# A change to a kernel

A Trainium2 kernel in Tile. Each change is traced through the code before it is run; then its result is given, and at the end why.

## The reference

~~~python
import numpy as np
def setup_inputs():
    batch, n_q_heads, n_kv_heads, seq, head_dim = (8, 8, 2, 1024, 64)
    return {'q': np.random.randn(batch, n_q_heads, seq, head_dim).astype(np.float32) * 0.1, 'k': np.random.randn(batch, n_kv_heads, seq, head_dim).astype(np.float32) * 0.1, 'v': np.random.randn(batch, n_kv_heads, seq, head_dim).astype(np.float32) * 0.1}
def reference(q: np.ndarray, k: np.ndarray, v: np.ndarray) -> np.ndarray:
    n_q_heads = q.shape[1]
    n_kv_heads = k.shape[1]
    heads_per_group = n_q_heads // n_kv_heads
    head_dim = q.shape[-1]
    scale = 1.0 / np.sqrt(head_dim)
    output = np.zeros_like(q)
    for g in range(n_kv_heads):
        q_start = g * heads_per_group
        q_end = q_start + heads_per_group
        q_group = q[:, q_start:q_end, :, :].copy()
        k_group = k[:, g:g + 1, :, :].copy()
        v_group = v[:, g:g + 1, :, :].copy()
        scores = scale * np.matmul(q_group, k_group.transpose(0, 1, 3, 2))
        scores_max = np.max(scores, axis=-1, keepdims=True)
        attn = np.exp(scores - scores_max)
        attn = attn / (np.sum(attn, axis=-1, keepdims=True) + 1e-08)
        output[:, q_start:q_end, :, :] = np.matmul(attn, v_group)
    return output.astype(np.float32)
import numpy as _np_drawn
_drawn = setup_inputs
def setup_inputs():
    _np_drawn.random.seed(158817809)
    return _drawn()
~~~

## The kernel

This version passes the check below.

~~~python
import math
from contextlib import ExitStack
import concourse.bass as bass
import concourse.tile as tile
from concourse import bass_utils, mybir
from concourse._compat import with_exitstack
M_PAIR = 240
M_SWITCH = 120
M_PV = 41
M_ACT = 920
M_SEM = 190
M_DP = 1210
M_D4 = 0.26
M_D2 = 0.52
M_DFIX = 70
M_NORM1 = 200
M_NORM2 = 690
M_START = 9000
class Plan:
    def __init__(self, njobs, ndve, look, nslots, burst, pieces):
        self.njobs = njobs
        self.ndve = ndve
        self.look = look
        self.nslots = nslots
        self.burst = burst
        self.ev = []
        self.pieces = pieces
        self.run()
    def seq(self):
        out = []
        for r in range(-self.look, self.njobs):
            a = []
            if r >= 0:
                a = [(r, c, "A") for c in range(8 - self.ndve(r))]
            d = []
            if r + self.look < self.njobs:
                j = r + self.look
                d = [(j, c, "D") for c in range(8 - self.ndve(j), 8)]
            if not a:
                out += d
                continue
            n = len(a) + len(d)
            k = 0
            for i in range(n):
                if d and k < len(d) and (i + 0.5) * len(d) >= (k + 0.5) * n:
                    out.append(d[k])
                    k += 1
                else:
                    out.append(a.pop(0))
            assert not a and k == len(d)
        return out
    def run(self):
        INF = float("inf")
        order = self.seq()
        npairs = len(order)
        score_done = {}
        slot_free = [M_START] * npairs
        p_ready = {}
        tPE = M_START
        mode = None
        tA = tD = M_START
        nxt = 0
        ia = 0
        aq = [i for i in range(npairs) if order[i][2] == "A"]
        dq = [i for i in range(npairs) if order[i][2] == "D"]
        ndve = {j: sum(1 for o in order if o[0] == j and o[2] == "D") for j in range(self.njobs)}
        ddone = {j: 0 for j in range(self.njobs)}
        dps = 0
        chains = []
        norms = []
        released = {}
        pv_job = 0
        pv_idx = 0
        out_free = M_START
        NPV = 64
        while True:
            progress = True
            while progress:
                progress = False
                if ia < len(aq) and aq[ia] in score_done:
                    i = aq[ia]
                    s = max(tA, score_done[i] + M_SEM)
                    if s <= tPE + 3000:
                        j, c, _ = order[i]
                        self.ev.append((s, "act", i, j, c))
                        tA = s + M_ACT
                        released[i] = tA + M_SEM
                        p_ready[(j, c)] = tA + M_SEM
                        ia += 1
                        progress = True
                cands = []
                if dps < len(dq) and dq[dps] in score_done:
                    i = dq[dps]
                    cands.append((max(tD, score_done[i] + M_SEM), 0, "pass", i))
                if norms:
                    cands.append((max(tD, norms[0][1]), 1, "norm", None))
                if chains:
                    cands.append((max(tD, chains[0][2]), 2, "chain", None))
                if cands:
                    s0 = min(x[0] for x in cands)
                    cands = [x for x in cands if x[0] <= s0 + 1]
                    cands.sort(key=lambda x: x[1])
                    s, _, kind, i = cands[0]
                    if s <= tPE:
                        progress = True
                        if kind == "pass":
                            j, c, _ = order[i]
                            self.ev.append((s, "dpass", i, j, c))
                            tD = s + M_DP
                            released[i] = tD + M_SEM
                            dps += 1
                            ddone[j] += 1
                            if ddone[j] == ndve[j]:
                                chains.append([j, 0, tD])
                        elif kind == "norm":
                            j = norms.pop(0)[0]
                            self.ev.append((s, "norm", None, j, None))
                            tD = s + M_NORM1 + M_NORM2
                            out_free = tD + M_SEM
                        else:
                            ch = chains[0]
                            j, st, _ = ch
                            cols = 1024 * ndve[j]
                            d = cols * (M_D4 if st < 2 else M_D2) + M_DFIX
                            self.ev.append((s, "dstep", st, j, None))
                            tD = s + d
                            ch[1] += 1
                            ch[2] = tD
                            if st == 3:
                                chains.pop(0)
                                for c in range(8 - ndve[j], 8):
                                    p_ready[(j, c)] = tD + M_SEM
            if nxt >= npairs and pv_job >= self.njobs:
                if not norms and not chains and ia == len(aq):
                    break
                tPE += 200
                continue
            def free_at(i):
                if i < self.nslots:
                    return M_START
                return released.get(i - self.nslots, INF)
            nfree = 0
            while nfree < self.burst and nxt + nfree < npairs and free_at(nxt + nfree) <= tPE + nfree * M_PAIR + 60:
                nfree += 1
            pv_ok = False
            if pv_job < self.njobs:
                if pv_idx == 0:
                    pv_ok = all(p_ready.get((pv_job, c), INF) <= tPE for c in range(8)) and out_free <= tPE
                else:
                    pv_ok = True
            left = npairs - nxt
            starving = tA - tPE < 700
            if nfree >= min(self.burst, left) > 0 or (nfree > 0 and (starving or not pv_ok)):
                if mode != "s":
                    tPE += M_SWITCH
                    mode = "s"
                for k in range(nfree):
                    j, c, e = order[nxt]
                    s = max(tPE, free_at(nxt))
                    self.ev.append((s, "score", nxt, j, c))
                    tPE = s + M_PAIR
                    score_done[nxt] = tPE
                    nxt += 1
            elif pv_ok:
                if mode != "v":
                    tPE += M_SWITCH
                    mode = "v"
                n = self.pieces
                self.ev.append((tPE, "pv", (pv_idx, pv_idx + n), pv_job, None))
                tPE += n * M_PV
                pv_idx += n
                if pv_idx == NPV:
                    norms.append((pv_job, tPE + M_SEM))
                    out_free = INF
                    pv_job += 1
                    pv_idx = 0
            else:
                tPE += 20
        self.end = max(tPE, tA, tD)
        self.tA, self.tD = tA, tD
        self.ev.sort(key=lambda e: e[0])
@with_exitstack
def kernel_body(
    ctx: ExitStack,
    tc: tile.TileContext,
    q: bass.AP,
    k: bass.AP,
    v: bass.AP,
    out: bass.AP,
):
    nc = tc.nc
    FP32 = mybir.dt.float32
    BF16 = mybir.dt.bfloat16
    U16 = mybir.dt.uint16
    AF = mybir.ActivationFunctionType
    ALU = mybir.AluOpType
    B, H, S, D = q.shape
    G = k.shape[1]
    HPG = H // G
    NC = S // 128
    HS = S // 2
    NJ = B * H
    scale = 1.0 / math.sqrt(D)
    EXP_A = scale * 128.0 / math.log(2.0)
    EXP_B = 127.0 * 128.0 + 0.2471
    EXP_K = 0.00256126
    EXP_R = 131.6199
    NSLOT = 3
    LOOK = 2
    QAHEAD = 5
    def ndve(j):
        return 2 if j % 3 else 1
    dram = ctx.enter_context(tc.tile_pool(name="dram", bufs=1, space=bass.MemoryType.DRAM))
    kvp = ctx.enter_context(tc.tile_pool(name="kvp", bufs=1))
    qp = ctx.enter_context(tc.tile_pool(name="qp", bufs=QAHEAD + 4))
    pp = ctx.enter_context(tc.tile_pool(name="pp", bufs=26))
    yp = ctx.enter_context(tc.tile_pool(name="yp", bufs=5))
    tp = ctx.enter_context(tc.tile_pool(name="tp", bufs=2))
    op = ctx.enter_context(tc.tile_pool(name="op", bufs=4))
    rp = ctx.enter_context(tc.tile_pool(name="rp", bufs=4))
    spsum = ctx.enter_context(tc.tile_pool(name="spsum", bufs=NSLOT, space=bass.MemoryType.PSUM))
    opsum = ctx.enter_context(tc.tile_pool(name="opsum", bufs=1, space=bass.MemoryType.PSUM))
    ctx.enter_context(tc.manual_schedule())
    va = kvp.tile([128, B * G, NC, D + 1], BF16, name="va")
    nc.vector.memset(va[:, :, :, D : D + 1], 1.0)
    kt = [[kvp.tile([128, 2, HS], BF16, name=f"kt{b}_{g}") for g in range(G)] for b in range(B)]
    qt = {}
    qd = {}
    def cast_q(j):
        b, h = divmod(j, H)
        t = dram.tile([HS, 2 * D], BF16, name=f"qd{j}")
        nc.gpsimd.dma_start(
            out=t.rearrange("(a x) d -> a (x d)", x=4),
            in_=q[b, h].rearrange("(a x) d -> a (x d)", x=8),
        )
        qd[j] = t
    kd = {}
    def cast_k(b, g):
        t = dram.tile([HS, 2 * D], BF16, name=f"kd{b}_{g}")
        nc.gpsimd.dma_start(
            out=t.rearrange("(a x) d -> a (x d)", x=4),
            in_=k[b, g].rearrange("(a x) d -> a (x d)", x=8),
        )
        kd[(b, g)] = t
    def cast_v(b, g):
        for par in range(2):
            nc.gpsimd.dma_start(
                out=va[:, b * G + g, par * (NC // 2) : (par + 1) * (NC // 2), 0:D],
                in_=v[b, g].rearrange("(c p two) d -> two p c d", p=128, two=2)[par],
            )
    def turn_k(b, g):
        t = kt[b][g]
        nc.sync.dma_start_transpose(out=t[:, 0:1, :], in_=kd[(b, g)])
        nc.sync.dma_start(out=t[D : 2 * D, 1, :], in_=t[0:D, 0, :])
        nc.sync.dma_start(out=t[0:D, 1, :], in_=t[D : 2 * D, 0, :])
    def turn_q(j):
        t = qp.tile([128, 1, HS], BF16, name="qt")
        nc.sync.dma_start_transpose(out=t, in_=qd[j])
        qt[j] = t
    plan = Plan(NJ, ndve, LOOK, NSLOT, 2, 8)
    def cast_for(j):
        b, h = divmod(j, H)
        if h % HPG == 0:
            cast_k(b, h // HPG)
        cast_q(j)
        if h % HPG == 0:
            cast_v(b, h // HPG)
    def turn_for(j):
        b, h = divmod(j, H)
        if h % HPG == 0:
            turn_k(b, h // HPG)
        turn_q(j)
    CAST_AHEAD = 8
    TURN_AHEAD = QAHEAD
    for j in range(CAST_AHEAD):
        cast_for(j)
    for j in range(TURN_AHEAD):
        turn_for(j)
    sps = {}
    pt = {}
    yt = {}
    ut = {}
    vt = {}
    ops = {}
    begun = set()
    def begin(j):
        if j in begun:
            return
        begun.add(j)
        if j + CAST_AHEAD < NJ:
            cast_for(j + CAST_AHEAD)
        if j + TURN_AHEAD < NJ:
            turn_for(j + TURN_AHEAD)
    def p_of(j, c):
        n = ndve(j)
        if c >= 8 - n:
            return yt[j].bitcast(BF16)[:, c - (8 - n), :, :]
        return pt[(j, c)]
    for _, kind, x, j, c in plan.ev:
        if kind == "score":
            b, h = divmod(j, H)
            t = kt[b][h // HPG]
            sp = spsum.tile([128, 2, HS], FP32, name="sp")
            sps[(j, c)] = sp
            par, cc = divmod(c, NC // 2)
            for half in range(2):
                lo = half * D
                slot = 0 if par == half else 1
                nc.tensor.matmul(
                    sp[:, half, :],
                    lhsT=t[lo : lo + D, slot, cc * 128 : (cc + 1) * 128],
                    rhs=qt[j][lo : lo + D, 0, :],
                    start=True,
                    stop=True,
                )
        elif kind == "act":
            p = pp.tile([128, 2, HS], BF16, name="pt")
            pt[(j, c)] = p
            nc.scalar.activation(out=p, in_=sps.pop((j, c)), func=AF.Exp, scale=scale)
            if c == 0:
                begin(j)
        elif kind == "dpass":
            n = ndve(j)
            if j not in yt:
                yt[j] = yp.tile([128, 2, 2, HS], U16, name="yt")
            nc.vector.tensor_scalar(
                out=yt[j][:, c - (8 - n), :, :], in0=sps.pop((j, c)),
                scalar1=EXP_A, scalar2=EXP_B, op0=ALU.mult, op1=ALU.add,
            )
        elif kind == "dstep":
            n = ndve(j)
            y = yt[j][:, 0:n, :, :]
            if x == 0:
                ut[j] = tp.tile([128, 2, 2, HS], U16, name="ut")
                nc.vector.tensor_scalar(
                    out=ut[j][:, 0:n], in0=y, scalar1=127, scalar2=None, op0=ALU.bitwise_and
                )
            elif x == 1:
                vt[j] = tp.tile([128, 2, 2, HS], BF16, name="vt")
                nc.vector.tensor_scalar(
                    out=vt[j][:, 0:n], in0=ut[j][:, 0:n], scalar1=-EXP_R, scalar2=EXP_K,
                    op0=ALU.add, op1=ALU.mult,
                )
            elif x == 2:
                nc.vector.tensor_tensor(
                    out=vt[j][:, 0:n], in0=ut[j][:, 0:n], in1=vt[j][:, 0:n], op=ALU.mult
                )
            else:
                nc.vector.tensor_tensor(out=y, in0=y, in1=vt[j][:, 0:n], op=ALU.add)
        elif kind == "pv":
            b, h = divmod(j, H)
            if x[0] == 0:
                ops[j] = opsum.tile([128, 2, 512], FP32, name="ops")
            for i in range(*x):
                par, r = divmod(i, 32)
                qs, ci = divmod(r, 8)
                nc.tensor.matmul(
                    ops[j][:, par, qs * (D + 1) : (qs + 1) * (D + 1)],
                    lhsT=p_of(j, ci)[:, par, qs * 128 : (qs + 1) * 128],
                    rhs=va[:, b * G + h // HPG, ci, :],
                    start=(ci == 0),
                    stop=(ci == 7),
                )
        else:
            b, h = divmod(j, H)
            o = ops.pop(j)[:, :, 0 : 4 * (D + 1)].rearrange("p a (s d) -> p a s d", d=D + 1)
            rec = rp.tile([128, 2, 4], FP32, name="rec")
            nc.vector.reciprocal(out=rec, in_=o[:, :, :, D])
            ost = op.tile([128, 4, 2, D], FP32, name="ost")
            nc.vector.tensor_tensor(
                out=ost.rearrange("p s a d -> p a s d"),
                in0=o[:, :, :, 0:D],
                in1=rec.unsqueeze(3).to_broadcast([128, 2, 4, D]),
                op=ALU.mult,
            )
            nc.sync.dma_start(
                out=out[b, h].rearrange("(s p two) d -> p s two d", p=128, two=2),
                in_=ost,
            )
            for cc in range(8):
                pt.pop((j, cc), None)
            yt.pop(j, None)
_INS = ['q', 'k', 'v']
_OUTS = [((8, 8, 1024, 64), 'float32')]
def kernel(**inputs):
    import numpy as _np
    import concourse.bacc as _bacc
    import concourse.tile as _tile
    from concourse import mybir as _mybir
    from concourse.bass_utils import run_bass_kernel_spmd as _run
    nc = _bacc.Bacc("TRN2", target_bir_lowering=False, num_devices=1)
    arrays, args = {}, []
    for name in _INS:
        a = _np.ascontiguousarray(inputs[name])
        if a.dtype.kind in "iu":
            a = a.astype(_np.int64)
        arrays[f"in_{name}_dram"] = a
        args.append(nc.dram_tensor(f"in_{name}_dram", a.shape, _mybir.dt.from_np(a.dtype), kind="ExternalInput").ap())
    for i, (shape, dtype) in enumerate(_OUTS):
        dt = _mybir.dt.from_np(_np.dtype(dtype))
        args.append(nc.dram_tensor(f"out_{i}_dram", shape, dt, kind="ExternalOutput").ap())
    with _tile.TileContext(nc) as tc:
        kernel_body(tc, *args)
    r = _run(nc, [arrays], core_ids=[0])
    got = tuple(r.results[0][f"out_{i}_dram"] for i in range(len(_OUTS)))
    return got[0]
~~~

## The check

Each version is built for the chip and then run in the instruction-level simulator with its race detector on. The run must end, and the outputs must be finite and agree with the reference within bounds. A version can fail by a data race, a semaphore race, a deadlock, NaN or inf, wrong values, a read of memory that it has not written, or a refusal by the build. The simulator fills memory that was never written with NaN and refuses most reads of bytes that still belong to an earlier tile. Tile gives a tile its slot at its first write; tiles of one tag take their slots in the order in which the code first writes them, while other ready work may be reordered; a deadlock over slots is found when the kernel is built. The race detector takes semaphore waits and drains, with what follows from them, as order. Queue order serves between TensorE's matmuls and transposes, except in the row-tile case below; on another engine it does not order a compute instruction's write after an earlier compute instruction's read, whatever the distance. It also counts as data races, when nothing orders them, two engines on one PSUM bank and 32-partition quadrant, reads included; two matmuls from different row tiles of one tiling mode into one bank and quadrant; and two Pool instructions in which different Q7 cores both read or both write the same 16 partitions, the cores being counted from each operand's start partition. A wait on an engine's compute instruction covers its earlier compute instructions. Most reads of SBUF or PSUM bytes last written under another tensor's name are refused, padding included.

## Change 1, to the kernel above

~~~diff
--- before.py
+++ after.py
@@ -4,180 +4,212 @@
 import concourse.tile as tile
 from concourse import bass_utils, mybir
 from concourse._compat import with_exitstack
-M_PAIR = 240
-M_SWITCH = 120
-M_PV = 41
-M_ACT = 920
+M_START = 9500
+M_QSTEP = 1300
+M_PAIR = 225
+M_SWITCH = 50
+M_PV = 40
+M_ACT = 931
 M_SEM = 190
-M_DP = 1210
+M_DP = 1245
 M_D4 = 0.26
 M_D2 = 0.52
-M_DFIX = 70
-M_NORM1 = 200
-M_NORM2 = 690
-M_START = 9000
+M_DFIX = 185
+M_GV = 0.84
+M_GFIX = 120
+M_GDMA = 700
+M_DLAT = 6000
+M_NORM = 390
+M_NORMS = 70
+INF = float("inf")
+PB = 7
+NPIECE = 8
 class Plan:
-    def __init__(self, njobs, ndve, look, nslots, burst, pieces):
-        self.njobs = njobs
-        self.ndve = ndve
+    def __init__(self, njobs, look, nchain, mxd, npt, nyt):
+        self.nj = njobs
         self.look = look
-        self.nslots = nslots
-        self.burst = burst
+        self.nchain = nchain
+        self.mxd = mxd
+        self.npt = npt
+        self.nyt = nyt
         self.ev = []
-        self.pieces = pieces
         self.run()
-    def seq(self):
-        out = []
-        for r in range(-self.look, self.njobs):
-            a = []
-            if r >= 0:
-                a = [(r, c, "A") for c in range(8 - self.ndve(r))]
-            d = []
-            if r + self.look < self.njobs:
-                j = r + self.look
-                d = [(j, c, "D") for c in range(8 - self.ndve(j), 8)]
-            if not a:
-                out += d
+    def run(self):
+        nj = self.nj
+        ev = self.ev
+        todo = [list(range(8)) for _ in range(nj)]
+        dcount = [0] * nj
+        qready = [M_START + M_QSTEP * j for j in range(nj)]
+        slot_free = [M_START] * 3
+        aq, dq = [], []
+        p_ready = [[INF] * 8 for _ in range(nj)]
+        tP = tA = tD = tG = M_START
+        mode = None
+        open_chain = []
+        chains = []
+        gq = []
+        norms = []
+        out_free = [M_START, M_START]
+        pc = 0
+        npc = nj * NPIECE
+        nch = 0
+        used_p = used_y = 0
+        a_of = [0] * nj
+        ch_left = {}
+        def ja():
+            for j in range(nj):
+                if todo[j]:
+                    return j
+            return nj
+        def pick_d():
+            a = ja()
+            lo = a + min(self.look, 1 + a)
+            for j in range(lo, nj):
+                if todo[j] and dcount[j] < self.mxd and qready[j] <= tP:
+                    return j
+                if j > lo + 2:
+                    break
+            if lo >= nj - 1:
+                for j in range(nj - 1, a + 1, -1):
+                    if todo[j] and dcount[j] < self.mxd:
+                        return j
+            return None
+        while True:
+            t = min(tP, tA, tD, tG)
+            if pc >= npc and not norms:
+                break
+            if tA == t:
+                if aq and aq[0][0] <= t:
+                    _, s, j, c = aq.pop(0)
+                    ev.append((t, "act", s, j, c))
+                    tA = t + M_ACT
+                    slot_free[s] = tA + M_SEM
+                    p_ready[j][c] = tA + M_SEM
+                else:
+                    tA = t + 10
                 continue
-            n = len(a) + len(d)
-            k = 0
-            for i in range(n):
-                if d and k < len(d) and (i + 0.5) * len(d) >= (k + 0.5) * n:
-                    out.append(d[k])
-                    k += 1
+            if tD == t:
+                done = False
+                if dq and dq[0][0] <= t:
+                    _, s, j, c = dq.pop(0)
+                    if not open_chain:
+                        nch += 1
+                        used_y += 1
+                        ch_left[nch - 1] = set()
+                    ch_left[nch - 1].add(j)
+                    k = len(open_chain)
+                    open_chain.append((j, c))
+                    ev.append((t, "dpass", s, (nch - 1, k), (j, c)))
+                    tD = t + M_DP
+                    slot_free[s] = tD + M_SEM
+                    a = ja()
+                    want = self.nchain if 3 < a < nj - 6 else 2
+                    if len(open_chain) >= want:
+                        chains.append(dict(id=nch - 1, pairs=open_chain, step=0, ready=tD))
+                        open_chain = []
+                    done = True
+                elif norms and norms[0][0] <= t:
+                    _, lo, hi = norms.pop(0)
+                    ev.append((t, "norm", (lo, hi), None, None))
+                    tD = t + M_NORM + M_NORMS * (hi - lo)
+                    out_free[lo // PB % 2] = tD + M_SEM
+                    done = True
                 else:
-                    out.append(a.pop(0))
-            assert not a and k == len(d)
-        return out
-    def run(self):
-        INF = float("inf")
-        order = self.seq()
-        npairs = len(order)
-        score_done = {}
-        slot_free = [M_START] * npairs
-        p_ready = {}
-        tPE = M_START
-        mode = None
-        tA = tD = M_START
-        nxt = 0
-        ia = 0
-        aq = [i for i in range(npairs) if order[i][2] == "A"]
-        dq = [i for i in range(npairs) if order[i][2] == "D"]
-        ndve = {j: sum(1 for o in order if o[0] == j and o[2] == "D") for j in range(self.njobs)}
-        ddone = {j: 0 for j in range(self.njobs)}
-        dps = 0
-        chains = []
-        norms = []
-        released = {}
-        pv_job = 0
-        pv_idx = 0
-        out_free = M_START
-        NPV = 64
-        while True:
-            progress = True
-            while progress:
-                progress = False
-                if ia < len(aq) and aq[ia] in score_done:
-                    i = aq[ia]
-                    s = max(tA, score_done[i] + M_SEM)
-                    if s <= tPE + 3000:
-                        j, c, _ = order[i]
-                        self.ev.append((s, "act", i, j, c))
-                        tA = s + M_ACT
-                        released[i] = tA + M_SEM
-                        p_ready[(j, c)] = tA + M_SEM
-                        ia += 1
-                        progress = True
-                cands = []
-                if dps < len(dq) and dq[dps] in score_done:
-                    i = dq[dps]
-                    cands.append((max(tD, score_done[i] + M_SEM), 0, "pass", i))
-                if norms:
-                    cands.append((max(tD, norms[0][1]), 1, "norm", None))
-                if chains:
-                    cands.append((max(tD, chains[0][2]), 2, "chain", None))
-                if cands:
-                    s0 = min(x[0] for x in cands)
-                    cands = [x for x in cands if x[0] <= s0 + 1]
-                    cands.sort(key=lambda x: x[1])
-                    s, _, kind, i = cands[0]
-                    if s <= tPE:
-                        progress = True
-                        if kind == "pass":
-                            j, c, _ = order[i]
-                            self.ev.append((s, "dpass", i, j, c))
-                            tD = s + M_DP
-                            released[i] = tD + M_SEM
-                            dps += 1
-                            ddone[j] += 1
-                            if ddone[j] == ndve[j]:
-                                chains.append([j, 0, tD])
-                        elif kind == "norm":
-                            j = norms.pop(0)[0]
-                            self.ev.append((s, "norm", None, j, None))
-                            tD = s + M_NORM1 + M_NORM2
-                            out_free = tD + M_SEM
-                        else:
-                            ch = chains[0]
-                            j, st, _ = ch
-                            cols = 1024 * ndve[j]
-                            d = cols * (M_D4 if st < 2 else M_D2) + M_DFIX
-                            self.ev.append((s, "dstep", st, j, None))
-                            tD = s + d
-                            ch[1] += 1
-                            ch[2] = tD
-                            if st == 3:
-                                chains.pop(0)
-                                for c in range(8 - ndve[j], 8):
-                                    p_ready[(j, c)] = tD + M_SEM
-            if nxt >= npairs and pv_job >= self.njobs:
-                if not norms and not chains and ia == len(aq):
-                    break
-                tPE += 200
+                    for ch in chains:
+                        if ch["ready"] <= t:
+                            cols = 1024 * len(ch["pairs"])
+                            st = ch["step"]
+                            ev.append((t, "dstep", st, ch["id"], len(ch["pairs"])))
+                            tD = t + M_DFIX + cols * (M_D4 if st == 0 else M_D2)
+                            ch["step"] += 1
+                            ch["ready"] = INF
+                            gq.append((tD + M_SEM, st, ch))
+                            if st == 1:
+                                chains.remove(ch)
+                            done = True
+                            break
+                if not done:
+                    if open_chain and not dq and ja() >= nj - 2:
+                        chains.append(dict(id=nch - 1, pairs=open_chain, step=0, ready=t))
+                        open_chain = []
+                    tD = t + 10
                 continue
-            def free_at(i):
-                if i < self.nslots:
-                    return M_START
-                return released.get(i - self.nslots, INF)
-            nfree = 0
-            while nfree < self.burst and nxt + nfree < npairs and free_at(nxt + nfree) <= tPE + nfree * M_PAIR + 60:
-                nfree += 1
+            if tG == t:
+                rdy = [x for x in gq if x[0] <= t]
+                if rdy:
+                    x = min(rdy, key=lambda y: (y[1] == 1, y[0]))
+                    gq.remove(x)
+                    _, st, ch = x
+                    cols = 1024 * len(ch["pairs"])
+                    if st == 0:
+                        ev.append((t, "gv", None, ch["id"], len(ch["pairs"])))
+                        tG = t + M_GFIX + cols * M_GV
+                        ch["ready"] = tG + M_SEM
+                    else:
+                        ev.append((t, "gadd", None, ch["id"], len(ch["pairs"])))
+                        tG = t + M_GDMA
+                        for j, c in ch["pairs"]:
+                            p_ready[j][c] = tG + M_DLAT
+                else:
+                    tG = t + 10
+                continue
+            a = ja()
+            free = [s for s in range(3) if slot_free[s] <= t + 30]
             pv_ok = False
-            if pv_job < self.njobs:
-                if pv_idx == 0:
-                    pv_ok = all(p_ready.get((pv_job, c), INF) <= tPE for c in range(8)) and out_free <= tPE
+            if pc < npc:
+                pv_ok = max(p_ready[pc // NPIECE]) <= t and out_free[pc // PB % 2] <= t
+            pick = None
+            if free:
+                runway = tA - t + M_ACT * len(aq)
+                dj = None
+                if not dq and len(chains) <= 2 and tD - t <= 450:
+                    if open_chain or used_y < self.nyt:
+                        dj = pick_d()
+                can_a = a < nj and len(aq) < 2 and qready[a] <= t and used_p < self.npt
+                if dj is not None and (aq or len(free) > 1 or not can_a):
+                    if runway > 500 or not can_a:
+                        pick = ("D", dj)
+                if pick is None and can_a:
+                    if len(free) > 1 or runway < 750 or not pv_ok or mode == "s":
+                        pick = ("A", a)
+            if pick:
+                if mode != "s":
+                    tP += M_SWITCH
+                    mode = "s"
+                kind, j = pick
+                s = free[0]
+                c = todo[j].pop(0) if kind == "A" else todo[j].pop()
+                ev.append((tP, "score", s, j, c))
+                tP += M_PAIR
+                slot_free[s] = INF
+                if kind == "A":
+                    aq.append((tP + M_SEM, s, j, c))
+                    a_of[j] += 1
+                    used_p += 1
                 else:
-                    pv_ok = True
-            left = npairs - nxt
-            starving = tA - tPE < 700
-            if nfree >= min(self.burst, left) > 0 or (nfree > 0 and (starving or not pv_ok)):
-                if mode != "s":
-                    tPE += M_SWITCH
-                    mode = "s"
-                for k in range(nfree):
-                    j, c, e = order[nxt]
-                    s = max(tPE, free_at(nxt))
-                    self.ev.append((s, "score", nxt, j, c))
-                    tPE = s + M_PAIR
-                    score_done[nxt] = tPE
-                    nxt += 1
+                    dcount[j] += 1
+                    dq.append((tP + M_SEM, s, j, c))
             elif pv_ok:
                 if mode != "v":
-                    tPE += M_SWITCH
+                    tP += M_SWITCH
                     mode = "v"
-                n = self.pieces
-                self.ev.append((tPE, "pv", (pv_idx, pv_idx + n), pv_job, None))
-                tPE += n * M_PV
-                pv_idx += n
-                if pv_idx == NPV:
-                    norms.append((pv_job, tPE + M_SEM))
-                    out_free = INF
-                    pv_job += 1
-                    pv_idx = 0
+                ev.append((tP, "pv", pc, pc // NPIECE, None))
+                tP += 8 * M_PV
+                pc += 1
+                if pc % PB == 0 or pc == npc:
+                    out_free[(pc - 1) // PB % 2] = INF
+                    norms.append((tP + M_SEM, (pc - 1) // PB * PB, pc))
+                if pc % NPIECE == 0:
+                    j = pc // NPIECE - 1
+                    used_p -= a_of[j]
+                    for ch in list(ch_left):
+                        ch_left[ch].discard(j)
+                        if not ch_left[ch]:
+                            del ch_left[ch]
+                            used_y -= 1
             else:
-                tPE += 20
-        self.end = max(tPE, tA, tD)
-        self.tA, self.tD = tA, tD
+                tP += 10
+        self.end = max(tP, tA, tD)
         self.ev.sort(key=lambda e: e[0])
 @with_exitstack
 def kernel_body(
@@ -194,6 +226,7 @@
     U16 = mybir.dt.uint16
     AF = mybir.ActivationFunctionType
     ALU = mybir.AluOpType
+    Sync = mybir.DependencyInfo(mybir.DependencyClass.Sync, mybir.DependencyReason.DATA)
     B, H, S, D = q.shape
     G = k.shape[1]
     HPG = H // G
@@ -205,43 +238,43 @@
     EXP_B = 127.0 * 128.0 + 0.2471
     EXP_K = 0.00256126
     EXP_R = 131.6199
-    NSLOT = 3
-    LOOK = 2
-    QAHEAD = 5
-    def ndve(j):
-        return 2 if j % 3 else 1
+    NCH = 4
+    NPT = 30
+    NYT = 5
+    plan = Plan(NJ, 4, NCH, 4, NPT - 2, NYT)
     dram = ctx.enter_context(tc.tile_pool(name="dram", bufs=1, space=bass.MemoryType.DRAM))
     kvp = ctx.enter_context(tc.tile_pool(name="kvp", bufs=1))
-    qp = ctx.enter_context(tc.tile_pool(name="qp", bufs=QAHEAD + 4))
-    pp = ctx.enter_context(tc.tile_pool(name="pp", bufs=26))
-    yp = ctx.enter_context(tc.tile_pool(name="yp", bufs=5))
-    tp = ctx.enter_context(tc.tile_pool(name="tp", bufs=2))
-    op = ctx.enter_context(tc.tile_pool(name="op", bufs=4))
+    ktp = ctx.enter_context(tc.tile_pool(name="ktp", bufs=5))
+    qp = ctx.enter_context(tc.tile_pool(name="qp", bufs=12))
+    pp = ctx.enter_context(tc.tile_pool(name="pp", bufs=NPT))
+    yp = ctx.enter_context(tc.tile_pool(name="yp", bufs=NYT))
+    up = ctx.enter_context(tc.tile_pool(name="up", bufs=1))
+    vp = ctx.enter_context(tc.tile_pool(name="vp", bufs=2))
     rp = ctx.enter_context(tc.tile_pool(name="rp", bufs=4))
-    spsum = ctx.enter_context(tc.tile_pool(name="spsum", bufs=NSLOT, space=bass.MemoryType.PSUM))
-    opsum = ctx.enter_context(tc.tile_pool(name="opsum", bufs=1, space=bass.MemoryType.PSUM))
+    psum = ctx.enter_context(tc.tile_pool(name="psum", bufs=1, space=bass.MemoryType.PSUM))
     ctx.enter_context(tc.manual_schedule())
+    sps = [psum.tile([128, 2, HS], FP32, name=f"sp{i}") for i in range(3)]
+    ops = [psum.tile([128, 512], FP32, name=f"ops{i}") for i in range(2)]
+    RING = PB * NPIECE
+    ost = kvp.tile([128, RING, D], FP32, name="ost")
     va = kvp.tile([128, B * G, NC, D + 1], BF16, name="va")
     nc.vector.memset(va[:, :, :, D : D + 1], 1.0)
-    kt = [[kvp.tile([128, 2, HS], BF16, name=f"kt{b}_{g}") for g in range(G)] for b in range(B)]
-    qt = {}
-    qd = {}
+    kt, qt, qd, kd = {}, {}, {}, {}
     def cast_q(j):
         b, h = divmod(j, H)
         t = dram.tile([HS, 2 * D], BF16, name=f"qd{j}")
-        nc.gpsimd.dma_start(
+        qd[j] = t
+        return nc.gpsimd.dma_start(
             out=t.rearrange("(a x) d -> a (x d)", x=4),
             in_=q[b, h].rearrange("(a x) d -> a (x d)", x=8),
         )
-        qd[j] = t
-    kd = {}
     def cast_k(b, g):
         t = dram.tile([HS, 2 * D], BF16, name=f"kd{b}_{g}")
-        nc.gpsimd.dma_start(
+        kd[(b, g)] = t
+        return nc.gpsimd.dma_start(
             out=t.rearrange("(a x) d -> a (x d)", x=4),
             in_=k[b, g].rearrange("(a x) d -> a (x d)", x=8),
         )
-        kd[(b, g)] = t
     def cast_v(b, g):
         for par in range(2):
             nc.gpsimd.dma_start(
@@ -249,15 +282,17 @@
                 in_=v[b, g].rearrange("(c p two) d -> two p c d", p=128, two=2)[par],
             )
     def turn_k(b, g):
-        t = kt[b][g]
+        t = ktp.tile([128, 2, HS], BF16, name="kt")
+        kt[(b, g)] = t
         nc.sync.dma_start_transpose(out=t[:, 0:1, :], in_=kd[(b, g)])
+    def copy_k(b, g):
+        t = kt[(b, g)]
         nc.sync.dma_start(out=t[D : 2 * D, 1, :], in_=t[0:D, 0, :])
-        nc.sync.dma_start(out=t[0:D, 1, :], in_=t[D : 2 * D, 0, :])
+        return nc.sync.dma_start(out=t[0:D, 1, :], in_=t[D : 2 * D, 0, :])
     def turn_q(j):
         t = qp.tile([128, 1, HS], BF16, name="qt")
+        qt[j] = t
         nc.sync.dma_start_transpose(out=t, in_=qd[j])
-        qt[j] = t
-    plan = Plan(NJ, ndve, LOOK, NSLOT, 2, 8)
     def cast_for(j):
         b, h = divmod(j, H)
         if h % HPG == 0:
@@ -269,19 +304,28 @@
         b, h = divmod(j, H)
         if h % HPG == 0:
             turn_k(b, h // HPG)
+            copy_k(b, h // HPG)
         turn_q(j)
-    CAST_AHEAD = 8
-    TURN_AHEAD = QAHEAD
-    for j in range(CAST_AHEAD):
+    CAST_AHEAD = 9
+    TURN_AHEAD = 7
+    cast_k(0, 0)
+    cast_q(0)
+    turn_k(0, 0)
+    turn_q(0)
+    first = copy_k(0, 0)
+    x = cast_q(1)
+    tc.add_manual_dep(x.ins, first.ins.name, Sync, reason="the first loads alone")
+    cast_q(2)
+    cast_v(0, 0)
+    for j in range(3, CAST_AHEAD):
         cast_for(j)
-    for j in range(TURN_AHEAD):
+    for j in range(1, TURN_AHEAD):
         turn_for(j)
-    sps = {}
     pt = {}
     yt = {}
     ut = {}
     vt = {}
-    ops = {}
+    where = {}
     begun = set()
     def begin(j):
         if j in begun:
@@ -292,23 +336,20 @@
         if j + TURN_AHEAD < NJ:
             turn_for(j + TURN_AHEAD)
     def p_of(j, c):
-        n = ndve(j)
-        if c >= 8 - n:
-            return yt[j].bitcast(BF16)[:, c - (8 - n), :, :]
+        if (j, c) in where:
+            ch, n = where[(j, c)]
+            return yt[ch].bitcast(BF16)[:, n, :, :]
         return pt[(j, c)]
     for _, kind, x, j, c in plan.ev:
         if kind == "score":
             b, h = divmod(j, H)
-            t = kt[b][h // HPG]
-            sp = spsum.tile([128, 2, HS], FP32, name="sp")
-            sps[(j, c)] = sp
+            t = kt[(b, h // HPG)]
             par, cc = divmod(c, NC // 2)
             for half in range(2):
                 lo = half * D
-                slot = 0 if par == half else 1
                 nc.tensor.matmul(
-                    sp[:, half, :],
-                    lhsT=t[lo : lo + D, slot, cc * 128 : (cc + 1) * 128],
+                    sps[x][:, half, :],
+                    lhsT=t[lo : lo + D, 0 if par == half else 1, cc * 128 : (cc + 1) * 128],
                     rhs=qt[j][lo : lo + D, 0, :],
                     start=True,
                     stop=True,
@@ -316,70 +357,75 @@
         elif kind == "act":
             p = pp.tile([128, 2, HS], BF16, name="pt")
             pt[(j, c)] = p
-            nc.scalar.activation(out=p, in_=sps.pop((j, c)), func=AF.Exp, scale=scale)
-            if c == 0:
-                begin(j)
+            nc.scalar.activation(out=p, in_=sps[x], func=AF.Exp, scale=scale)
+            begin(j)
         elif kind == "dpass":
-            n = ndve(j)
-            if j not in yt:
-                yt[j] = yp.tile([128, 2, 2, HS], U16, name="yt")
+            ch, n = j
+            where[c] = j
+            if n == 0:
+                yt[ch] = yp.tile([128, NCH, 2, HS], U16, name="yt")
             nc.vector.tensor_scalar(
-                out=yt[j][:, c - (8 - n), :, :], in0=sps.pop((j, c)),
+                out=yt[ch][:, n, :, :], in0=sps[x],
                 scalar1=EXP_A, scalar2=EXP_B, op0=ALU.mult, op1=ALU.add,
             )
+        elif kind == "dstep" and x == 0:
+            ut[j] = up.tile([128, NCH, 2, HS], U16, name="ut")
+            nc.vector.tensor_scalar(
+                out=ut[j][:, 0:c], in0=yt[j][:, 0:c], scalar1=127, scalar2=None,
+                op0=ALU.bitwise_and,
+            )
+        elif kind == "gv":
+            vt[j] = vp.tile([128, NCH, 2, HS], BF16, name="vt")
+            nc.gpsimd.tensor_scalar(
+                out=vt[j][:, 0:c], in0=ut[j][:, 0:c], scalar1=-EXP_R, scalar2=EXP_K,
+                op0=ALU.add, op1=ALU.mult,
+            )
         elif kind == "dstep":
-            n = ndve(j)
-            y = yt[j][:, 0:n, :, :]
-            if x == 0:
-                ut[j] = tp.tile([128, 2, 2, HS], U16, name="ut")
-                nc.vector.tensor_scalar(
-                    out=ut[j][:, 0:n], in0=y, scalar1=127, scalar2=None, op0=ALU.bitwise_and
-                )
-            elif x == 1:
-                vt[j] = tp.tile([128, 2, 2, HS], BF16, name="vt")
-                nc.vector.tensor_scalar(
-                    out=vt[j][:, 0:n], in0=ut[j][:, 0:n], scalar1=-EXP_R, scalar2=EXP_K,
-                    op0=ALU.add, op1=ALU.mult,
-                )
-            elif x == 2:
-                nc.vector.tensor_tensor(
-                    out=vt[j][:, 0:n], in0=ut[j][:, 0:n], in1=vt[j][:, 0:n], op=ALU.mult
-                )
-            else:
-                nc.vector.tensor_tensor(out=y, in0=y, in1=vt[j][:, 0:n], op=ALU.add)
+            nc.vector.tensor_tensor(
+                out=vt[j][:, 0:c], in0=ut[j][:, 0:c], in1=vt[j][:, 0:c], op=ALU.mult
+            )
+        elif kind == "gadd":
+            nc.gpsimd.dma_start(
+                out=yt[j][:, 0:c].rearrange("p n a s -> p (n a s)"),
+                in_=vt[j][:, 0:c].rearrange("p n a s -> p (n a s)"),
+                accum_op=ALU.add,
+                max_dma_last_dim=2048,
+            )
         elif kind == "pv":
             b, h = divmod(j, H)
-            if x[0] == 0:
-                ops[j] = opsum.tile([128, 2, 512], FP32, name="ops")
-            for i in range(*x):
-                par, r = divmod(i, 32)
-                qs, ci = divmod(r, 8)
+            qs, par = divmod(x % NPIECE, 2)
+            lo = x % PB * (D + 1)
+            for ci in range(8):
                 nc.tensor.matmul(
-                    ops[j][:, par, qs * (D + 1) : (qs + 1) * (D + 1)],
+                    ops[x // PB % 2][:, lo : lo + D + 1],
                     lhsT=p_of(j, ci)[:, par, qs * 128 : (qs + 1) * 128],
                     rhs=va[:, b * G + h // HPG, ci, :],
                     start=(ci == 0),
                     stop=(ci == 7),
                 )
         else:
-            b, h = divmod(j, H)
-            o = ops.pop(j)[:, :, 0 : 4 * (D + 1)].rearrange("p a (s d) -> p a s d", d=D + 1)
-            rec = rp.tile([128, 2, 4], FP32, name="rec")
-            nc.vector.reciprocal(out=rec, in_=o[:, :, :, D])
-            ost = op.tile([128, 4, 2, D], FP32, name="ost")
+            lo, hi = x
+            n = hi - lo
+            o = ops[lo // PB % 2][:, 0 : n * (D + 1)].rearrange("p (s d) -> p s d", d=D + 1)
+            rec = rp.tile([128, PB], FP32, name="rec")
+            nc.vector.reciprocal(out=rec[:, 0:n], in_=o[:, :, D])
+            r = lo % RING
             nc.vector.tensor_tensor(
-                out=ost.rearrange("p s a d -> p a s d"),
-                in0=o[:, :, :, 0:D],
-                in1=rec.unsqueeze(3).to_broadcast([128, 2, 4, D]),
+                out=ost[:, r : r + n, :],
+                in0=o[:, :, 0:D],
+                in1=rec[:, 0:n].unsqueeze(2).to_broadcast([128, n, D]),
                 op=ALU.mult,
             )
-            nc.sync.dma_start(
-                out=out[b, h].rearrange("(s p two) d -> p s two d", p=128, two=2),
-                in_=ost,
-            )
-            for cc in range(8):
-                pt.pop((j, cc), None)
-            yt.pop(j, None)
+            for j in range(NJ):
+                if lo < (j + 1) * NPIECE <= hi:
+                    b, h = divmod(j, H)
+                    r = j * NPIECE % RING
+                    nc.sync.dma_start(
+                        out=out[b, h].rearrange("(s p two) d -> p s (two d)", p=128, two=2),
+                        in_=ost[:, r : r + NPIECE, :].rearrange("p (s two) d -> p s (two d)", two=2),
+                    )
+                    for cc in range(8):
+                        pt.pop((j, cc), None)
 _INS = ['q', 'k', 'v']
 _OUTS = [((8, 8, 1024, 64), 'float32')]
 def kernel(**inputs):
~~~

### Trace

**1. The diff, hunk by hunk.**
- Constants and `Plan`: new planner with three score slots, chains of up to 4 pairs, events `gv` and `gadd`, output pieces grouped by `PB = 7`.
- `Sync`: a dependency object for one manual edge.
- Pools: `ktp` 5, `qp` 12, `pp` 30, `yp` 5, `up` 1, `vp` 2, `op` removed; PSUM tiles `sp0..2`, `ops0..1` and SBUF ring `ost` live for the whole kernel.
- `cast_q`, `cast_k` return the DMA; `turn_k` allocates from `ktp`; `copy_k` split off.
- Prologue reordered; `CAST_AHEAD` 9, `TURN_AHEAD` 7.
- `p_of` goes through `where`; score writes `sps[x]`; `begin(j)` on every act.
- `yt`, `ut`, `vt` become `[128, 4, 2, 512]`; the scale step moves to GpSimd; the final add becomes an accumulating DMA.
- pv writes `ops[x // PB % 2]`; norm writes `ost` and stores finished jobs.

**2. Space.** Per partition in KiB: `va` 16·8·65·2 B = 16.25, `ost` 56·64·4 B = 14, `ktp` 10, `qp` 12, `pp` 60, `yp` 5×8 = 40, `up` 8, `vp` 16, `rp` under 1. About 177, under the roughly 208 usable. PSUM: 3×2 + 2×1 = 8 banks, exactly full.

**3. Score slots.** Each half writes its own bank of `sps[x]`, so the two row tiles (partitions 0 and 64) never share a bank within one event. Across events half 0 always uses rows 0–63 and bank 0. `slot_free[s]` is `INF` from the score until the act or dpass event is issued, so code order per slot is write, read, write, and Tile orders these on one tile. Each score has one reader only. Closed.

**4. pv and norm indices.** Piece 0: `ops[0]`, columns 0:65. Piece 6: columns 390:455, inside 512. Piece 7: `ops[1]`, column 0, qs 3, par 1. Piece 511: 511//7 = 73, `ops[1]`, column 0, norm (511, 512), n = 1. Groups run one after another, so a later `start` clears bits only of finished groups and leaves their data. `out_free[...] = INF` holds piece 14 back until norm (0, 7) is emitted. Piece index `qs*2+par` matches `(s two)` in the store.

**5. The ring.** Norms start at multiples of 7, jobs at multiples of 8, and 56 is a multiple of both, so no slice wraps. Job 0 is stored at norm (7, 14), reading rows 0:8, all written. Rows 0:7 are rewritten at norm (56, 63), later in the code than that store. Job 6 is stored at norm (49, 56). Job 63: r = 504 % 56 = 0; norm (504, 511) writes rows 0:7, norm (511, 512) writes row 7 and stores. All 64 jobs are stored once.

**6. Loads.** The prologue casts jobs 0–8 and turns 0–6; `begin(j)` casts j+9 and turns j+7. With `mxd` = 4 every job has at least four acts, so every `begin` runs. Does a D score reach a `qt` not yet turned? `pick_d` scans lo = a+min(4, 1+a) up to lo+3, at most a+7. When job a is current, the last pairs of a−1 were scored, and `len(aq) < 2` means earlier acts of a−1 were emitted, so jobs up to a+6 are turned. Job a+7 needs lo..lo+2 all at four D pairs; job lo+2 would have filled while being third in the scan, which needs VectorE to run well over four pairs per job. A dpass costs 1245 plus chain and norm time against 931 per act, so it takes fewer than half. At a = 0 the scan ends at job 4. No missing key.

**7. The single `ut` slot.** Step 0 writes `ut[j]`; `gv` and step 1 read it. With `bufs=1` a second chain's step 0 needs the first chain's step 1 finished. Both are VectorE instructions, and `tc.manual_schedule()` with a time-sorted event list is written to keep code order. Does the plan ever emit step 0 of chain B before step 1 of chain A? After A's step 0, `ch["ready"] = INF`; the loop `for ch in chains: if ch["ready"] <= t` skips A and takes any later ready chain. Nothing counts `ut` use, unlike `used_p` and `used_y`. The window runs from A's step 0 to A's step 1.

**8. The start, chains of two (`want` = 2 while a ≤ 3).** t = 9500: only job 0 is ready; A scores at 9550, 9775, 10190 fill three slots. Job 1 is ready at 10800. The first slot frees at 11086; `aq` is non-empty, runway about 740, so D (1,7) is scored; dpass at about 11480 to 12725. The next slot frees at 12017, when `tD - t` is about 700, so A takes it. The dpass slot frees at 12915: D, dpass about 13300 to 14545; chain 0 closes. Meanwhile `tD - t <= 450` holds from 14095, so a D score may be queued.

Step 0 takes 185 + 2048·0.26 = 717, `gv` 120 + 2048·0.84 = 1840, with two 190 waits: A is not ready for 2937 after step 0 starts. In that time B must complete two passes of 1245. Passes have priority. With one B pass done before A's step 0 (queued as above), B needs only one more: A step 0 (717), B's second pass (1245, plus up to several hundred waiting for its slot), B closes about 2000–2500 after A's step 0 began, before 2937. A is still unready, so B's step 0 is emitted.

**9. Is that pattern met?** A's step 0 runs only when `dq` holds nothing ready. After a pass ends, a new D needs a free slot; ScalarE frees one every 931, the dpass slot frees 190 after the pass. A D picked inside the last 450 of a pass is ready about 415 later, near the end of that pass; if it lands just after, step 0 goes first and both B passes follow: 717 + 2490 = 3207 > 2937, safe. If it lands before, the overlap of step 8 arises. For chains of four the window is 1250 + 3560 + 380 = 5190; B needs 4980 plus gaps if it starts after step 0, 3735 if one pass came first. The exact phase over about 40 chains cannot be run by hand. `len(chains) <= 2` permits several open chains. In that order B's step 0 waits for the `ut` slot, released only by A's step 1, which stands behind it on VectorE: a slot cycle found at build. The timings leave this open rather than certain; `up` = 1 beside `vp` = 2 and a 177 KiB total gives no guard in the code.

**10. The accumulating DMA.** Source `vt` is bf16, destination `yt` is uint16, with add. The Trainium skill, "DMA: Bandwidth & Descriptors", ties both cast and accumulate to the GpSimd queue, which is the issuer here. It does not say how a negative bf16 addend meets a uint16 destination. The addend u·(u−131.6)·0.00256 lies between −11 and 0. If it were clamped to 0 before the add, the result is the uncorrected exponential, wrong by up to 6 % per weight on a minority of chunks; near score 0 this biases those chunks. A refusal or a deviation is possible. Tile orders the DMA after step 1 through the `vt` tile and before pv through the `yt` tile.

**11. GpSimd neighbours.** `gv` operands are SBUF, start at partition 0, each core on its own 16 partitions. `vt` slots: a third `gv` waits for a `gadd` two chains back, emitted earlier unless three chains overlap. `yt` count equals `nyt`; `pt` has two spare. `kt`: j..j+7 spans three groups of five slots; `qt` eight of twelve.

**12. Weighing.** Indices, banks, ring and loads close. Two risks remain: the unguarded single `ut` slot, met first since it would stop the build, and the mixed-dtype accumulate. Step 8 shows the overlap is reachable with the plan's own numbers and has many chances to occur. The forecast is a deadlock over the `ut` slot, with a pass as the next most likely result.

Verdict before the run: it deadlocks (chance of passing: 40 in 100).

### Result

The version passed the check.

## Why change 1 passed

A near version deadlocked:

~~~text
DeadlockException: Deadlock detected!
Tile pt_2217 (needed by I-2218, InstActivation from kernel.py::356) is waiting for a slot of tag 'pt' (without tag= or offset=, a tile's tag is its name) of pool 'pp' (bufs=26); all of that tag's slots are held by pt_1819, pt_1833, pt_1853, pt_1875, pt_1889, pt_1910, pt_1925, pt_1929, pt_1942, pt_1947, pt_1968, pt_1988, pt_2002, pt_2023, pt_2039, pt_2056, pt_2062, pt_2082, pt_2104, pt_2118, pt_2139, pt_2158, pt_2162, pt_2171, pt_2176, pt_2197.
If the tiles on a line above must be live at the same time, raise bufs= for their tag or give some of them another tag.
  line 442, in kernel: with _tile.TileContext(nc) as tc:
~~~

From that version to this one (the hunks that bear on the fault; 6 others are left out):

~~~diff
--- before.py
+++ after.py
@@ -20,15 +20,17 @@
 M_GDMA = 700
 M_DLAT = 6000
-M_NORM = 940
-M_NORMH = 650
+M_NORM = 390
+M_NORMS = 70
 INF = float("inf")
-NPV = 64
+PB = 7
+NPIECE = 8
 class Plan:
-    def __init__(self, njobs, look, nchain, mxd, half_from):
+    def __init__(self, njobs, look, nchain, mxd, npt, nyt):
         self.nj = njobs
         self.look = look
         self.nchain = nchain
         self.mxd = mxd
-        self.half_from = half_from
+        self.npt = npt
+        self.nyt = nyt
         self.ev = []
         self.run()
@@ -49,8 +51,10 @@
         norms = []
         out_free = [M_START, M_START]
-        pvj = pvi = 0
+        pc = 0
+        npc = nj * NPIECE
         nch = 0
-        dwant_stop = False
-        lastD = 0
+        used_p = used_y = 0
+        a_of = [0] * nj
+        ch_left = {}
         def ja():
             for j in range(nj):
@@ -166,6 +164,7 @@
                 dj = None
                 if not dq and len(chains) <= 2 and tD - t <= 450:
-                    dj = pick_d()
-                can_a = a < nj and len(aq) < 2 and qready[a] <= t
+                    if open_chain or used_y < self.nyt:
+                        dj = pick_d()
+                can_a = a < nj and len(aq) < 2 and qready[a] <= t and used_p < self.npt
                 if dj is not None and (aq or len(free) > 1 or not can_a):
                     if runway > 500 or not can_a:
@@ -186,4 +185,6 @@
                 if kind == "A":
                     aq.append((tP + M_SEM, s, j, c))
+                    a_of[j] += 1
+                    used_p += 1
                 else:
                     dcount[j] += 1
@@ -193,18 +194,18 @@
                     tP += M_SWITCH
                     mode = "v"
-                n = 8
-                ev.append((tP, "pv", (pvi, pvi + n), pvj, None))
-                tP += n * M_PV
-                pvi += n
-                half = pvj >= self.half_from
-                if pvi == NPV // 2:
-                    out_free[0] = INF
-                    if half:
-                        norms.append((tP + M_SEM, pvj, 0))
-                if pvi == NPV:
-                    out_free[1] = INF
-                    norms.append((tP + M_SEM, pvj, 1 if half else 2))
-                    pvj += 1
-                    pvi = 0
+                ev.append((tP, "pv", pc, pc // NPIECE, None))
+                tP += 8 * M_PV
+                pc += 1
+                if pc % PB == 0 or pc == npc:
+                    out_free[(pc - 1) // PB % 2] = INF
+                    norms.append((tP + M_SEM, (pc - 1) // PB * PB, pc))
+                if pc % NPIECE == 0:
+                    j = pc // NPIECE - 1
+                    used_p -= a_of[j]
+                    for ch in list(ch_left):
+                        ch_left[ch].discard(j)
+                        if not ch_left[ch]:
+                            del ch_left[ch]
+                            used_y -= 1
             else:
                 tP += 10
@@ -239,19 +240,22 @@
     EXP_R = 131.6199
     NCH = 4
-    plan = Plan(NJ, 4, NCH, 4, NJ - 3)
+    NPT = 30
+    NYT = 5
+    plan = Plan(NJ, 4, NCH, 4, NPT - 2, NYT)
     dram = ctx.enter_context(tc.tile_pool(name="dram", bufs=1, space=bass.MemoryType.DRAM))
     kvp = ctx.enter_context(tc.tile_pool(name="kvp", bufs=1))
     ktp = ctx.enter_context(tc.tile_pool(name="ktp", bufs=5))
     qp = ctx.enter_context(tc.tile_pool(name="qp", bufs=12))
-    pp = ctx.enter_context(tc.tile_pool(name="pp", bufs=26))
-    yp = ctx.enter_context(tc.tile_pool(name="yp", bufs=5))
+    pp = ctx.enter_context(tc.tile_pool(name="pp", bufs=NPT))
+    yp = ctx.enter_context(tc.tile_pool(name="yp", bufs=NYT))
     up = ctx.enter_context(tc.tile_pool(name="up", bufs=1))
     vp = ctx.enter_context(tc.tile_pool(name="vp", bufs=2))
-    op = ctx.enter_context(tc.tile_pool(name="op", bufs=4))
     rp = ctx.enter_context(tc.tile_pool(name="rp", bufs=4))
     psum = ctx.enter_context(tc.tile_pool(name="psum", bufs=1, space=bass.MemoryType.PSUM))
     ctx.enter_context(tc.manual_schedule())
     sps = [psum.tile([128, 2, HS], FP32, name=f"sp{i}") for i in range(3)]
-    ops = psum.tile([128, 2, 512], FP32, name="ops")
+    ops = [psum.tile([128, 512], FP32, name=f"ops{i}") for i in range(2)]
+    RING = PB * NPIECE
+    ost = kvp.tile([128, RING, D], FP32, name="ost")
     va = kvp.tile([128, B * G, NC, D + 1], BF16, name="va")
     nc.vector.memset(va[:, :, :, D : D + 1], 1.0)
~~~

The weakest place is the `pt` tag. Each act takes a tile from `pp`, and its slot returns only after the pv matmuls of that job. The rule comes from the message: when all slots of a tag are held and the waiting tile must be live with them, the build deadlocks.

In the near version `can_a` had no count, and `pt_2217` (I-2218, an activation) found all 26 slots of `pp` held. The message does not name the other side. Likely the releasing pv matmuls stood behind a score that needed the stalled act's `sps` slot.

This version closes it in code. `used_p += 1` runs at each A score, `used_p -= a_of[j]` runs after the job's last pv piece, and `can_a` requires `used_p < self.npt`. With `NPT - 2` = 28 against `bufs=NPT` = 30, at most 28 tiles have pv readers still to be emitted, so every act finds a slot whose readers stand earlier in the code. Whether the guard alone or the larger pool alone suffices is not run.

The first kernel took its `pt` tiles by the same line with `bufs=26`, likely protected by its fixed order and short VectorE-only chains.

`up` with `bufs=1` has no guard here; the run shows no cycle on it. The bf16-into-uint16 accumulate passed in the simulator; the chip is not run.

The trace in hindsight. Step 8 assumed "a D score may be queued" without checking for a free slot, and misran the plan. The first two slots free at 11091 and 12022, not 11086 and 12017, because an idle engine steps by 10. The third score falls at 10000, not 10190; runway at the first D is about 1700, not 740. At 12885 `aq` is empty, so `(aq or len(free) > 1 or not can_a)` fails and A takes the slot. The second dpass runs 13525–14770. A queued D is ready 415 after its pick, so `tD - t <= 450` leaves 14320–14355, when no slot is free; step 0 goes first. Two more passes need 2490 against 2220.

Step 9's window of 5190 includes A's own 1250 on VectorE; 3940 remain, so 4980 never fits and 3735 leaves 205.

Step 7 also took code order as fixed, though the check allows other ready work to be reordered; how `manual_schedule` treats this is not shown. Step 12's "reachable" was never demonstrated. Step 10's addend reaches about −11.1, a little below its −11. Step 11 gave `pt` four words.

To carry over. When a build-time planner decides the emission order, check each pool tag for a live-tile counter held at or below `bufs`. For a tag without one, run the planner's branch conditions with real times until the bad order actually appears before forecasting a slot deadlock.
